# A change to a kernel

A Trainium2 kernel in raw Bass. Each change is traced through the code before it is run; then its result is given, and at the end why.

## The inputs

From the reference program:

~~~python
D_MODEL = 1024
BATCH = 1
SEQ = 512
DEPTH = 1
DEC_BATCH = 8
DEC_SEQ = 8
PAST_LEN = 2048
PAGE_SIZE = 128
ROPE_THETA = 500000.0
EPS = 1e-6
H_A = 8
HKV_A = 2
DH_A = 64
ROT_A = DH_A // 4
H_IDX = 4
D_IDX = 64
ROT_IDX = D_IDX // 4
TOPK_MAX = 256
H_B = 8
DN_B = 64
DR_B = 32
DV_B = 64
D_CQ = 384
D_C = 256
PEER_HEADS = 8
N_KEYS = 128
N_EXPERTS = N_KEYS * N_KEYS
D_KEY = 128
PEER_TOPK = 16
Q_BLOCK = 128
PEER_BLOCK = 128
IN_WIDTHS = (H_A * DH_A, HKV_A * DH_A, HKV_A * DH_A, H_IDX * D_IDX, D_IDX, H_IDX, D_CQ, D_C, DR_B)
IN_OFFSETS = tuple(sum(IN_WIDTHS[:i + 1]) for i in range(len(IN_WIDTHS) - 1))
D_IN = sum(IN_WIDTHS)
D_MIX = H_A * DH_A + H_B * DV_B
kernel_name = "hymba_dsa_mla_peer_step"
_drawn_inputs = setup_inputs
def setup_inputs(seed: int = 0) -> dict:
    key = jax.random.key(seed)
    ks = jax.random.split(key, 32)
    f32 = jnp.float32
    n_pages = PAST_LEN // PAGE_SIZE
    n_used = DEC_BATCH * n_pages
    n_phys = n_used + max(1, n_used // 4)
    def nrm(k, shape, scale=1.0):
        return jax.random.normal(k, shape, f32) * scale
    def gain(k, d):
        return 1.0 + 0.05 * jax.random.normal(k, (d,), f32)
    page_table = jax.random.permutation(ks[7], n_phys)[:n_used].reshape(DEC_BATCH, n_pages).astype(jnp.int32)
    return {
        'x_prompt': nrm(ks[0], (BATCH, SEQ, D_MODEL)),
        'x_sample': nrm(ks[1], (DEC_BATCH, DEC_SEQ, D_MODEL)),
        'cache_a_k': nrm(ks[2], (n_phys, PAGE_SIZE, HKV_A, DH_A)),
        'cache_a_v': nrm(ks[3], (n_phys, PAGE_SIZE, HKV_A, DH_A)),
        'cache_a_kidx': nrm(ks[4], (n_phys, PAGE_SIZE, D_IDX)),
        'cache_b_ckv': nrm(ks[5], (n_phys, PAGE_SIZE, D_C)),
        'cache_b_kpe': nrm(ks[6], (n_phys, PAGE_SIZE, DR_B)),
        'page_table': page_table,
        'g_norm_mix': gain(ks[8], D_MODEL),
        'w_in': nrm(ks[9], (D_MODEL, D_IN), D_MODEL ** -0.5),
        'g_q_a': gain(ks[10], DH_A),
        'g_k_a': gain(ks[11], DH_A),
        'g_k_idx': gain(ks[12], D_IDX),
        'g_cq': gain(ks[13], D_CQ),
        'w_uq': nrm(ks[14], (D_CQ, H_B * (DN_B + DR_B)), D_CQ ** -0.5),
        'g_ckv': gain(ks[15], D_C),
        'w_uk': nrm(ks[16], (D_C, H_B * DN_B), D_C ** -0.5),
        'w_uv': nrm(ks[17], (D_C, H_B * DV_B), D_C ** -0.5),
        'g_q_b': gain(ks[18], DN_B + DR_B),
        'g_k_b': gain(ks[19], DN_B + DR_B),
        'w_out': nrm(ks[20], (D_MIX, D_MODEL), D_MIX ** -0.5),
        'g_norm_ffn': gain(ks[21], D_MODEL),
        'w_peer_q': nrm(ks[22], (D_MODEL, PEER_HEADS * D_KEY), D_MODEL ** -0.5),
        'peer_sub_keys': nrm(ks[23], (PEER_HEADS, 2, N_KEYS, D_KEY // 2), (D_KEY // 2) ** -0.5),
        'peer_u': nrm(ks[24], (N_EXPERTS, D_MODEL), D_MODEL ** -0.5),
        'peer_v': nrm(ks[25], (N_EXPERTS, D_MODEL), PEER_HEADS ** -0.5),
    }
def setup_inputs(seed=0):
    import zlib
    import numpy as np
    out = dict(_drawn_inputs(seed))
    spreads = {}
    factors = {'g_q_a': 3.614, 'g_cq': 3.957, 'g_q_b': 4.176, 'g_k_b': 3.906}
    for name, (base, spread) in spreads.items():
        noise = np.random.default_rng([zlib.crc32(name.encode()), seed]).standard_normal(out[name].shape)
        drawn = base * np.exp(spread * noise) if base else spread * noise
        out[name] = __import__('jax').numpy.asarray(drawn.astype(out[name].dtype))
    for name, factor in factors.items():
        out[name] = (out[name] * factor).astype(out[name].dtype)
    return out
~~~

## The kernel

This version passes the check below. Parts that the changes do not touch are left out, as marked.

~~~python
from contextlib import ExitStack
import concourse.bass as bass
from concourse import mybir
F32 = mybir.dt.float32
I32 = mybir.dt.int32
BF16 = mybir.dt.bfloat16
U32 = mybir.dt.uint32
ALU = mybir.AluOpType
ACT = mybir.ActivationFunctionType
AX = mybir.AxisListType.X
ds = bass.ds
P = 128
D = 1024
SEQ = 512
NB, NT = 8, 8
NTOK = NB * NT
# ... lines 17 to 21 left out
HI, DI = 4, 64
HB, DN, DR, DV = 8, 64, 32, 64
DQK = DN + DR
DCQ, DC = 384, 256
# ... lines 26 to 29 left out
KD = D // P
NTILE = SEQ // P + 1
# ... lines 32 to 42 left out
def program(nc, a, o):
    ctx = ExitStack()
    with ctx:
        def sb(name, shape, dt=F32):
            return ctx.enter_context(nc.sbuf_tensor(name, shape, dt))
        def sem(name):
            return ctx.enter_context(nc.semaphore(name))
        ident = sb("ident", [P, P])
# ... lines 51 to 53 left out
        rope_a = tables[:, SEQ + 384:SEQ + 384 + 16 * NTILE].rearrange("p (s t k) -> p s t k", s=2, t=NTILE)
        rope_b = tables[:, SEQ + 384 + 16 * NTILE:].rearrange("p (s t k) -> p s t k", s=2, t=NTILE)
        g_cols = sb("g_cols", [P, KD + DCQ // P])
# ... lines 57 to 61 left out
        stat = sb("stat", [P, 64])
        xall = sb("xall", [P, NTILE, D])
# ... lines 64 to 96 left out
        w_uq = work.view(DCQ // P, HB * DQK)
        cur = work.view(DIN)
        xn = work.view(D)
        xT = work.view(2, KD, P)
        cqT = work.view(DCQ // P, P)
# ... lines 102 to 104 left out
        cur_sq = [work.view(HA + KVA, DH), work.view(DI), vb[:, NTILE - 1, 0:DCQ], work.view(DC)]
        up_sq = cur[:, 0:2 * HB * DQK]
        ki2 = work.view(2 * DI)
# ... lines 108 to 112 left out
        HBUF_AT = SIZE - 2 * D
        ATT_END = KEPT_END + 11108
        att = Region(KEPT_END, ATT_END)
        s_cur = att.view(2, SEQ)
        P_CUR_AT = att.at
        p_cur = att.view(2, SEQ)
        pT = att.view(2, SEQ)
        o_blk = att.view(2, KD, P)
        assert KTOP_P == P and KTOP_S == 8 * 32
        sel = att.view(3, SEQ)
# ... lines 123 to 125 left out
        early = Region(OT_AT, OT_AT + 4 * D)
        relus = [None, Region(P_CUR_AT, P_CUR_AT + 2 * SEQ).view(HI, 2 * P), early.view(HI, 3 * P), early.view(HI, 4 * P)]
        hbuf = Region(HBUF_AT, HBUF_AT + D).view(D)
        ukT = Region(HBUF_AT, HBUF_AT + D).view(4, DC)
        sk = Region(HBUF_AT + D, SIZE).view(PH * 2, DK // 2)
        after = Region(ATT_END, HBUF_AT)
        g_ffn = after.view(D)
# ... lines 133 to 143 left out
        w_out = after.view(KD, D)
        X_END = 7816
        EXTRA = 6
        ring = [Region(X_END + r * D, KEPT_END).view(D) for r in range(EXTRA)]
        ring.append(tables[:, 0:D])
        ring.append(Region(HBUF_AT + D, SIZE).view(D))
        ring += [Region(W_OUT_PLACE + c * D, W_OUT_PLACE + KD * D).view(D) for c in range(KD)]
# ... lines 151 to 172 left out
        mixer = Region(X_END + EXTRA * D, KEPT_END)
# ... lines 174 to 211 left out
        w_q0 = [X.view(D), X.view(D), ring[0], ring[1], ring[2], ring[EXTRA + 1]]
# ... lines 213 to 221 left out
        h_now = ctx.enter_context(nc.psum_tensor("h_now", [P, D], F32))
        ps = [ctx.enter_context(nc.psum_tensor(f"ps{i}", [P, 512], F32)) if i not in (1, 4) else h_now[:, 512 * (i // 4):512 * (i // 4) + 512] for i in range(8)]
        ident_in = sem("ident_in")
        g_mix_in = sem("g_mix_in")
        const_in = sem("const_in")
        w_in_in = [sem(f"w_in_in{i}") for i in range(4)]
        x0_in = sem("x0_in")
        x_in = sem("x_in")
        weights_in = sem("weights_in")
        x_sum = sem("x_sum")
# ... lines 232 to 238 stand in the diff
        cur_mean = sem("cur_mean")
        cur_root = sem("cur_root")
        cur_normed = sem("cur_normed")
        cur_turned = sem("cur_turned")
        latents_ready = sem("latents_ready")
        up_done = sem("up_done")
        up_ready = sem("up_ready")
        up_mean = sem("up_mean")
        up_root = sem("up_root")
        up_normed = sem("up_normed")
        up_turned = sem("up_turned")
        tile_kept = sem("tile_kept")
        rows_out = sem("rows_out")
        rows_left = sem("rows_left")
        S = {n: sem(n) for n in (
# ... lines 254 to 263 left out
        landed = [sem(f"landed{r}") for r in range(NRING)]
# ... lines 265 to 287 left out
        SHARES = [(38, 54, 3, 4), (100, 160, 2, 3), (167, 184, 1, 2), (258, 275, 1, 2), (362, 480, 3, 5), (480, 496, 1, 2), (SEQ, STEPS, 1, 2)]
        def on_dve(m):
            k = m + LAG
            for k0, k1, part, whole in SHARES:
                if k0 <= k < k1:
                    return m < SEQ and m * part % whole < part
# ... lines 294 to 372 left out
        def unit(n):
# ... lines 374 to 378 left out
            g, c = i // 2, i % 2
            r = slice(64 * c, 64 * c + 64)
# ... lines 381 to 393 stand in the diff
            sp.dma_start(ones[:], a["c_ones"]).then_inc(const_in, 16)
            sp.dma_start(new_keys[:], a["c_new_keys"]).then_inc(const_in, 16)
# ... lines 396 to 398 left out
            def row(name, n):
                return a[name].rearrange("(o d) -> o d", o=1).broadcast_to([P, n])
            sp.dma_start(g_kidx[:], row("g_k_idx", DI)).then_inc(const_in, 16)
            sp.dma_start(g_ckv[:], row("g_ckv", DC)).then_inc(const_in, 16)
            sp.dma_start(g_qk[:, 0, :], row("g_q_b", DQK)).then_inc(const_in, 16)
# ... lines 404 to 409 stand in the diff
                    out = o[f"{dst}_{name}"]
                    rows = out[t * P:(t + 1) * P, :] if dst == "p" else out
# ... lines 412 to 417 stand in the diff
                sp.sem_inc(rows_left, 1)
            sp.wait_ge(cur_normed, NTILE)
# ... lines 420 to 422 left out
            def load_w_out(dst, c0, w, s):
                for k in range(KVA):
                    rows = a["w_out"][k * G * DH:(k + 1) * G * DH, c0:c0 + w].rearrange("(g d) n -> d g n", g=G)
                    sp.dma_start(dst[k * DH:(k + 1) * DH, 0:G, :], rows).then_inc(s, 16)
                sp.dma_start(dst[:, G:, :], a["w_out"][HA * DH:, c0:c0 + w].rearrange("(c p) n -> p c n", p=P)).then_inc(s, 16)
            def load_w_q0(c, s):
                sp.dma_start(w_q0[c % 6][:], a["w_peer_q"][c * P:(c + 1) * P, :]).then_inc(s, 16)
            sp.wait_ge(proj_done, 4 * NTILE)
            sp.dma_start(g_ffn[:], row("g_norm_ffn", D)).then_inc(S["g_ffn_in"], 16)
# ... lines 432 to 434 left out
            load_w_out(w_out, 0, D, S["w_out_in"])
# ... lines 436 to 477 left out
            def y_store(t):
# ... lines 479 to 481 left out
                dst = o["p_y"][t * P:(t + 1) * P, :] if t < NTILE - 1 else o["s_y"]
                sp.dma_start(dst, xall[0:P if t < NTILE - 1 else NTOK, t, :]).then_inc(S["y_out"], 16)
# ... lines 484 to 497 left out
        def _(pool):
            for c in range(KD):
                pool.dma_start(w_in[:, c, :], a["w_in"][c * P:(c + 1) * P, :]).then_inc(w_in_in[c // 2], 16)
# ... lines 501 to 567 left out
        def _(act):
            sc = nc.scalar.activation
            def x_square(t):
                sc(xn[:], xall[:, t, :], ACT.Square, accum_out=stat[:, 0:1]).then_inc(x_sum, 1)
# ... lines 572 to 590 stand in the diff
                for i in range(2):
                    sc(qbT[:, 4 * i:4 * i + 4, cols], ps[i][0:DQK, :].rearrange("p (g k) -> p g k", g=4), ACT.Copy)
                    last = sc(kbT[:, 4 * i:4 * i + 4, cols], ps[6 + i][0:DQK, :].rearrange("p (g k) -> p g k", g=4), ACT.Copy)
# ... lines 594 to 598 left out
                act.wait_ge(up_mean, t + 1)
                sc(stat[:, 32:48], stat[:, 32:48], ACT.Sqrt).then_inc(up_root, 1)
# ... lines 601 to 612 stand in the diff
                sc(ckvT[:], ps[6][:, 0:2 * P].rearrange("p (c k) -> p c k", c=2), ACT.Copy)
                sc(qaT[:, :, cols], ps[0][:].rearrange("p (g k) -> p g k", g=G), ACT.Copy)
# ... lines 615 to 620 left out
                qb2 = qb[:].rearrange("p h d -> p (h d)")
                sc(qb2[:, 0:512], ps[0][:], ACT.Copy)
# ... lines 623 to 630 stand in the diff
            def keep_latents_s():
                act.wait_ge(cur_turned, NTILE)
                for c in range(3):
                    sc(cqT[:, c, :], ps[6][:, c * P:c * P + P], ACT.Copy, scale=g_cols[:, KD + c:KD + c + 1])
# ... lines 635 to 637 left out
            def keep_up_s():
# ... lines 639 to 642 left out
                sc(qiT[:, :, S_COLS], ps[6][:, 256:512].rearrange("p (g k) -> p g k", g=2), ACT.Copy).then_inc(up_ready, 1)
# ... lines 644 to 646 left out
                    last = sc(qbT[:, 4 * i:4 * i + 4, S_COLS], ps[6 + i][0:DQK, :].rearrange("p (g k) -> p g k", g=4), ACT.Copy)
                last.then_inc(tile_kept, 1)
# ... lines 649 to 662 stand in the diff
            def keep_index(i):
                for h in range(HI):
# ... lines 665 to 706 left out
            def norm(t, junk):
                hold(act, S["mixed"], 2 * t + 2)
                sc(junk, xall[:, t, :], ACT.Square, accum_out=stat[:, 40:41]).then_inc(x_sum, 1)
# ... lines 710 to 734 left out
            for n in range(NU):
                blk, kind, nk, q, keys, values, chunk, col, scale = unit(n)
                act.wait_ge(S["biased"], n + 1)
                hold(act, S["p_turned"], n - 1)
                sc(p_cur[:, n % 2, 0:nk], s_cur[:, n % 2, 0:nk], ACT.Exp, scale=scale, bias=stat[:, 2 + n % 2:3 + n % 2],
# ... lines 740 to 804 left out
            def mixer_b(b):
# ... lines 806 to 830 left out
                sc(s_s[:], s_s[:], ACT.Exp, scale=DQK ** -0.5).then_inc(S["b_exped"], 1)
# ... lines 832 to 849 left out
            def index_rows():
                for q in range(5):
                    yield
                    act.wait_ge(S["i_rows"], q + 1)
                    src = ps[3 + 2 * (q % 2)][0:NTOK, :]
                    if q < 4:
                        in_order = i_row[0:NTOK, 0:PAST].rearrange("t (p j) -> t j p", j=PART)
                        sc(in_order[:, 4 * q:4 * q + 4, :], src.rearrange("t (j p) -> t j p", j=4), ACT.Copy).then_inc(S["i_kept"], 1)
                    else:
                        sc(i_row[0:NTOK, PAST:PAST + NT], src[:, 0:NT], ACT.Copy).then_inc(S["i_kept"], 1)
# ... lines 860 to 879 left out
            def mixer_a(b):
# ... lines 881 to 897 left out
                sc(sa_s[:], sa_s[:], ACT.Exp, scale=DH ** -0.5).then_inc(S["a_exped"], 1)
# ... lines 899 to 906 left out
            def latent():
# ... lines 908 to 913 left out
                act.drain()
# ... lines 915 to 927 left out
            for k in range(STEPS):
# ... lines 929 to 934 left out
                if 0 <= m < NCOLS:
# ... lines 936 to 939 left out
                    if not on_dve(m):
                        act.wait_ge(landed[r], landing["v", t, n])
                        sc(ring[r][:], ring[r][:], ACT.Copy, scale=wts[:, t % 2, n:n + 1]).then_inc(S["v_scaled"], 1)
# ... lines 943 to 947 left out
        def _(dve):
            v = nc.vector
            def settle():
                dve.drain()
            def rope(x, n, half, tab, t):
                shape = [P, n, half]
                cos = tab[:, 0, t:t + 1, :].broadcast_to(shape)
                sin = tab[:, 1, t:t + 1, :].broadcast_to(shape)
                x1, x2 = x[:, :, 0:half], x[:, :, half:2 * half]
                tmp = [rt[:, i, 0:n * half].rearrange("p (n k) -> p n k", n=n) for i in range(4)]
# ... lines 958 to 964 left out
                settle()
            def x_norm(t):
# ... lines 967 to 975 stand in the diff
                for sq, (c0, w) in zip(cur_sq, at_cols):
                    x = cur[:, c0:c0 + w]
# ... lines 978 to 986 left out
                v.tensor_scalar(stat[:, 27:28], stat[:, 27:28], 1.0 / DCQ, EPS, ALU.mult, ALU.add)
                v.tensor_scalar(stat[:, 28:29], stat[:, 28:29], 1.0 / DC, EPS, ALU.mult, ALU.add).then_inc(cur_mean, 1)
                dve.wait_ge(cur_root, t + 1)
                v.reciprocal(stat[:, 16:29], stat[:, 16:29])
                settle()
                heads = cur[:, 0:640].rearrange("p (h d) -> p h d", d=DH)
                v.tensor_tensor(heads, heads, stat[:, 16:26].unsqueeze(2).broadcast_to([P, 10, DH]), ALU.mult)
                v.tensor_scalar(cur[:, OCQ:OCQ + DCQ], cur[:, OCQ:OCQ + DCQ], stat[:, 27:28], None, ALU.mult)
# ... lines 995 to 998 left out
                v.tensor_tensor(heads[:, 0:HA], heads[:, 0:HA], g_heads[:, 0:1, :].broadcast_to([P, HA, DH]), ALU.mult)
                v.tensor_tensor(heads[:, HA:], heads[:, HA:], g_heads[:, 1:2, :].broadcast_to([P, KVA, DH]), ALU.mult)
# ... lines 1001 to 1003 left out
                rope(cur[:, OKPE:OKPE + DR].unsqueeze(1), 1, 16, rope_b, t)
                last = v.tensor_copy(ki2[:].rearrange("p (a d) -> p a d", a=2), cur[:, OKI:OKI + DI].unsqueeze(1).broadcast_to([P, 2, DI]))
                if t < NTILE - 1:
                    dve.wait_ge(tile_kept, t + 1)
                    last = v.tensor_copy(kb[:, :, DN:DQK], cur[:, OKPE:OKPE + DR].unsqueeze(1).broadcast_to([P, HB, DR]))
                last.then_inc(cur_normed, 1)
            def norm_up(t):
                dve.wait_ge(up_ready, t + 1)
# ... lines 1012 to 1022 left out
                v.reciprocal(stat[:, 32:32 + n], stat[:, 32:32 + n])
                settle()
                for i, x in reversed(list(enumerate(both))):
# ... lines 1026 to 1040 stand in the diff
            seen = [causal[:, 384 - i * P:384 - i * P + (i + 1) * P] for i in range(4)]
            def sum_index(i):
                dve.wait_ge(S["idx_relu"], HI * i)
# ... lines 1044 to 1048 left out
            def diagonals():
                for h in range(HI):
                    last = v.tensor_scalar(w_diag[0:NTOK, h, :], ident[0:NTOK, 0:NTOK], wi[0:NTOK, 4, h:h + 1], (HI * DI) ** -0.5, ALU.mult, ALU.mult)
                last.then_inc(S["w_diag"], 1)
            sum_index(1)
            def mix_add(t, banks):
                for j, bank in enumerate(banks):
                    dve.wait_ge(S["o_up"], 2 * t + 2 if t < 2 else 4 + KD)
                    x1 = xall[:, t, 512 * j:512 * j + 512]
                    v.tensor_tensor(x1, x1, ps[bank][:], ALU.add).then_inc(S["mixed"], 1)
            def norm(t):
                yield
                dve.wait_ge(x_sum, NTILE + t + 1)
                v.tensor_scalar(stat[:, 41:42], stat[:, 40:41], 1.0 / D, EPS, ALU.mult, ALU.add).then_inc(x_mean, 1)
# ... lines 1063 to 1065 left out
                v.reciprocal(stat[:, 43:44], stat[:, 42:43])
                settle()
                v.scalar_tensor_tensor(hbuf[:], xall[:, t, :], stat[:, 43:44], g_ffn[:], ALU.mult, ALU.mult).then_inc(S["h_row"], 1)
# ... lines 1069 to 1072 left out
            def out(n):
                blk, kind, nk, q, keys, values, chunk, col, scale = unit(n)
# ... lines 1075 to 1078 left out
            def invert(n):
                dve.wait_ge(S["exped"], n + 1)
                v.reciprocal(stat[:, 6 + n % 2:7 + n % 2], stat[:, 4 + n % 2:5 + n % 2])
# ... lines 1082 to 1085 left out
            def choose_experts(t, h0=0, h1=PH):
# ... lines 1087 to 1091 left out
                def top16(values, indices, scores, n):
                    half = n // 2
                    for x in range(n):
                        v.max(values(x)[:, 0:8], scores(x))
                        if x == half - 1:
# ... lines 1097 to 1099 left out
                    for x in range(n):
                        v.max_index(indices(x)[:, 0:8], values(x)[:, 0:8], scores(x))
                        if x == half - 1:
# ... lines 1103 to 1105 left out
                    for x in range(n):
                        v.match_replace(scores(x), values(x)[:, 0:8], scores(x), TAKEN)
                        if x == half - 1:
# ... lines 1109 to 1111 left out
                    for x in range(n):
                        v.max(values(x)[:, 8:16], scores(x))
                        if x == half - 1:
# ... lines 1115 to 1117 left out
                    for x in range(n):
                        v.max_index(indices(x)[:, 8:16], values(x)[:, 8:16], scores(x))
                        if x == half - 1:
# ... lines 1121 to 1125 left out
                for i0, i1, w, at in ((0, 4, TK, 0), (4, TK, 4, 4 * TK)):
                    n = i1 - i0
                    v.tensor_tensor(cand[:, h0:h1, at:at + n * w].rearrange("p h (i j) -> p h i j", i=n), sv[:, h0:h1, 0, i0:i1].unsqueeze(3).broadcast_to([P, heads, n, w]),
                                    sv[:, h0:h1, 1, 0:w].unsqueeze(2).broadcast_to([P, heads, n, w]), ALU.add)
# ... lines 1130 to 1152 left out
                for half in range(2):
                    place = cib[:, half, h0:h1].rearrange("p h k -> p (h k)").unsqueeze(2).broadcast_to([P, heads * TK, TK])
                    v.tensor_tensor(hot[:, h0 * TK:h1 * TK], place, iota16_b.unsqueeze(1).broadcast_to([P, heads * TK, TK]), ALU.is_equal)
# ... lines 1156 to 1158 left out
                    v.tensor_tensor(hot4, hot4, sif[:, h0:h1, half, :].unsqueeze(2).broadcast_to([P, heads, TK, TK]), ALU.mult)
                    settle()
                    yield
                    v.tensor_reduce(esel[:, half, h0:h1], hot4, AX, ALU.add)
# ... lines 1163 to 1166 left out
                v.tensor_tensor(cv[:, h0:h1], cv[:, h0:h1], m_gate[:, h0:h1].unsqueeze(2).broadcast_to([P, heads, TK]), ALU.subtract).then_inc(S["f_centered"], 1)
                yield
                v.scalar_tensor_tensor(experts[:, t, h0 * TK:h1 * TK].unsqueeze(1), esel[:, 0:1, h0:h1].rearrange("p a h k -> p a (h k)"), float(NK),
# ... lines 1170 to 1177 left out
                v.reciprocal(m_gate[:, h0:h1], m_gate[:, h0:h1])
                settle()
                v.tensor_tensor(gates[:, t, h0 * TK:h1 * TK].rearrange("p (h k) -> p h k", h=heads), cv[:, h0:h1], m_gate[:, h0:h1].unsqueeze(2).broadcast_to([P, heads, TK]), ALU.mult)
# ... lines 1181 to 1183 left out
            for n in range(NU):
                blk, kind, nk, q, keys, values, chunk, col, scale = unit(n)
# ... lines 1186 to 1190 left out
                v.tensor_scalar(stat[:, 2 + n % 2:3 + n % 2], stat[:, n % 2:n % 2 + 1], -scale, None, ALU.mult).then_inc(S["biased"], 1)
# ... lines 1192 to 1235 left out
            def mixer_b(b):
# ... lines 1237 to 1273 left out
                v.tensor_scalar(m_diag[0:NTOK, :], ident[0:NTOK, 0:NTOK], stat[0:NTOK, 20:21], None, ALU.mult).then_inc(S["bm_diag"], 1)
# ... lines 1275 to 1277 left out
                v.tensor_tensor(s_s[:], s_s[:], ps[2][:, P:P + NTOK].unsqueeze(1).broadcast_to([P, NPG + 1, NTOK]), ALU.subtract).then_inc(S["b_centered"], 1)
# ... lines 1279 to 1291 left out
            def index():
# ... lines 1293 to 1295 left out
                for b in range(NB):
# ... lines 1297 to 1301 left out
                    v.scalar_tensor_tensor(w_relu[:, NPG:, :], ps[5][:, 0:HI * NT].unsqueeze(1), 0.0, w, ALU.max, ALU.mult).then_inc(S["i_evac"], 1)
# ... lines 1303 to 1421 left out
            def mixer_a(b):
                for j in range(12):
                    for i, (g0, g1) in enumerate(((0, 8), (8, 16), (16, 17))):
                        if j == (5, 9, 11)[i]:
                            n = g1 - g0
                            dve.wait_ge(S["a_scored"], 3 * b + i + 1)
                            m = sel_s[:, g0:g1, b * NT:(b + 1) * NT].unsqueeze(2).broadcast_to([P, n, HA, NT])
# ... lines 1429 to 1438 left out
                v.tensor_scalar(a_diag[0:NTOK, :], ident[0:NTOK, 0:NTOK], stat[0:NTOK, 22:23], None, ALU.mult).then_inc(S["am_diag"], 1)
# ... lines 1440 to 1442 left out
                v.tensor_tensor(sa_s[:], sa_s[:], ps[5][:, 0:NTOK].unsqueeze(1).broadcast_to([P, NPG + 1, NTOK]), ALU.subtract).then_inc(S["a_centered"], 1)
# ... lines 1444 to 1450 left out
                v.reciprocal(stat[0:NTOK, 23:24], ps[3][0:NTOK, P:P + 1])
# ... lines 1452 to 1456 left out
            def mix_sample():
# ... lines 1458 to 1460 left out
                for j, bank in enumerate((3, 5)):
                    x1 = xall[:, NTILE - 1, 512 * j:512 * j + 512]
                    v.tensor_tensor(x1, x1, ps[bank][:], ALU.add).then_inc(S["mixed"], 1)
                yield
            def y_add(t):
# ... lines 1466 to 1468 left out
                for j, bank in enumerate((3, 5)):
                    n = P if t < NTILE - 1 else NTOK
                    x1 = xall[0:n, t, 512 * j:512 * j + 512]
# ... lines 1472 to 1482 left out
            for k in range(STEPS):
# ... lines 1484 to 1499 left out
                if 0 <= m < NCOLS and on_dve(m):
# ... lines 1501 to 1504 left out
                    v.scalar_tensor_tensor(xall[:, t, :], ring[r][:], wts[:, t % 2, n:n + 1], xall[:, t, :], ALU.mult, ALU.add).then_inc(S["v_mixed"], 1)
# ... lines 1506 to 1514 left out
            v.tensor_tensor(accT[:, :, 0:NTOK], accT[:, :, 0:NTOK], accT[:, :, NTOK:2 * NTOK], ALU.add).then_inc(S["accT_s"], 1)
            all_of(y_add(NTILE - 1))
# ... lines 1517 to 1530 stand in the diff
                for c in range(k0, k1):
                    last = te.matmul(ps[2 + i][:, 0:w], xT[:, t % 2, c, :], w_in[:, c, c0:c0 + w], start=(c == 0), stop=(c == KD - 1))
                if k1 == KD:
                    last.then_inc(proj_done, 1)
            def turn_cur(t):
                pe.wait_ge(cur_normed, t + 1)
                pe.wait_ge(tile_kept, t + 1)
                for g in range(G):
                    te.transpose(ps[0][:, g * P:(g + 1) * P], cur[:, g * P:(g + 1) * P], ident[:])
                te.transpose(ps[1][:, 0:P], cur[:, OKA:OKA + P], ident[:])
                for c in range(3):
                    te.transpose(ps[1][:, (c + 1) * P:(c + 2) * P], cur[:, OCQ + c * P:OCQ + (c + 1) * P], ident[:])
                for c in range(2):
                    te.transpose(ps[6][:, c * P:(c + 1) * P], cur[:, OCKV + c * P:OCKV + (c + 1) * P], ident[:])
                te.transpose(ps[6][:, 2 * P:3 * P], ki2[:], ident[:])
                for c in range(2):
                    last = te.transpose(ps[7][:, c * P:(c + 1) * P], cur[:, OQI + c * P:OQI + (c + 1) * P], ident[:])
                last.then_inc(cur_turned, 1)
            def up(t):
# ... lines 1550 to 1555 left out
                    te.matmul(ps[6][:], ckvT[:, c, :], w_uk[:, c, :], start=(c == 0), stop=(c == 1))
                for c in range(2):
                    last = te.matmul(ps[7][:], ckvT[:, c, :], w_uv[:, c, :], start=(c == 0), stop=(c == 1))
# ... lines 1559 to 1566 stand in the diff
                    last = te.transpose(ps[6 + h // 4][0:DQK, (h % 4) * P:(h % 4 + 1) * P], kb[:, h, :], ident[:])
                last.then_inc(up_turned, 1)
            def project(t):
                pe.wait_ge(xT_ready, t + 2)
                project_group(t + 1, 0)
                if t:
                    turn_qk(t - 1)
                project_group(t + 1, 1)
                turn_cur(t)
# ... lines 1576 to 1584 stand in the diff
                pe.wait_ge(tile_kept, NTILE)
                for c in range(3):
                    te.transpose(ps[6][:, c * P:(c + 1) * P], cur[:, OCQ + c * P:OCQ + (c + 1) * P], ident[:])
                te.transpose(ps[6][:, 3 * P:], ki2[:], ident[:])
                for g in range(G):
                    last = te.transpose(ps[7][:, g * P:(g + 1) * P], cur[:, g * P:(g + 1) * P], ident[:])
                last.then_inc(cur_turned, 1)
            def up_s():
# ... lines 1593 to 1597 left out
                for c in range(2):
                    last = te.transpose(ps[6][:, 256 + c * P:256 + (c + 1) * P], cur[:, OQI + c * P:OQI + (c + 1) * P], ident[:])
                last.then_inc(up_done, 1)
            def turn_q_s():
                pe.wait_ge(up_normed, NTILE)
# ... lines 1603 to 1609 stand in the diff
                for i, (c0, w) in enumerate(group_cols(DIN)):
# ... lines 1611 to 1619 stand in the diff
                for h in range(HI):
                    if i == 1:
                        pe.wait_ge(cur_ready, 4 * (NTILE - 1) + h + 1)
# ... lines 1623 to 1630 left out
            def prepare():
# ... lines 1632 to 1638 left out
                for i in range(2):
                    hold(pe, S["qabs_ready"], i)
                    for h in range(4):
                        for c in range(2):
                            last = te.transpose(ps[6 + h // 2][0:DN, (h % 2) * DC + c * P:(h % 2) * DC + (c + 1) * P], w_uk[:, c, (4 * i + h) * DN:(4 * i + h + 1) * DN], ident[:])
# ... lines 1644 to 1656 left out
                for h in range(PH):
                    last = te.transpose(ps[6 + h // 4][:, (h % 4) * P:(h % 4 + 1) * P], sk[:, 2 * h:2 * h + 2, :].rearrange("p a d -> p (a d)"), ident[:])
                last.then_inc(S["sk_turned"], 1)
            def score(n):
                blk, kind, nk, q, keys, values, chunk, col, scale = unit(n)
                te.matmul(ps[n % 2][:, 0:nk], q, keys, start=True, stop=True).then_inc(S["scored"], 1)
            def attend(n):
                blk, kind, nk, q, keys, values, chunk, col, scale = unit(n)
# ... lines 1665 to 1669 left out
            def turn_o(blk):
# ... lines 1671 to 1678 left out
                for c in range(KD):
                    last = te.transpose(ps[6 + c // 4][:, (c % 4) * P:(c % 4 + 1) * P], o_blk[:, blk % 2, c, :], ident[:])
# ... lines 1681 to 1697 left out
            def score_keys(j, bank):
                for x in range(4):
                    h, half = 4 * (j // 2) + x, j % 2
                    r = slice(64 * half, 64 * half + 64)
                    last = te.matmul(ps[bank][:, x * P:(x + 1) * P], qpT[r, h, :], skT[r, h, :], start=True, stop=True)
                last.then_inc(S["routed"], 1)
            def first_route():
                pe.wait_ge(S["h_row"], 1)
                pe.wait_ge(S["oT_ready"], 3)
                for c in range(KD):
                    last = te.transpose(ps[6 + c // 4][:, (c % 4) * P:(c % 4 + 1) * P], hbuf[:, c * P:(c + 1) * P], ident[:])
# ... lines 1709 to 1735 left out
            for n in range(NU):
# ... lines 1737 to 1739 left out
                for k in range(blk + 1):
                    last = te.transpose(ps[2 + n % 2][:, k * P:(k + 1) * P], p_cur[:, n % 2, k * P:(k + 1) * P], ident[:])
# ... lines 1742 to 1762 left out
            def route(t, packed=False):
# ... lines 1764 to 1766 left out
                for c in range(KD):
                    last = te.transpose(ps[3 + 2 * (c // 4)][:, (c % 4) * P:(c % 4 + 1) * P], hbuf[:, c * P:(c + 1) * P], ident[:])
# ... lines 1769 to 1793 left out
            def mixer_b(b):
                n0 = (NPG + 1) * b
                cols = slice(b * NT, (b + 1) * NT)
                for q in range(NPG + 4):
# ... lines 1798 to 1801 left out
                    if 0 <= g <= NPG:
                        dst = ps[0][:, 3 * P:3 * P + NTOK].rearrange("p (h t) -> p h t", h=HB)
# ... lines 1804 to 1829 left out
                te.transpose(ps[2][0:NTOK, 0:P], m_s[:], ident[:]).then_inc(S["bm_turned"], 1)
# ... lines 1831 to 1852 left out
            def index():
                for b in range(NB):
# ... lines 1855 to 1865 left out
                    for g in range(NPG + 1):
                        dst = (ps[3][:, g * 32:g * 32 + 32] if g < NPG else ps[5][:, 0:32]).rearrange("p (h t) -> p h t", h=HI)
# ... lines 1868 to 1872 left out
            def index_rows():
                pe.wait_ge(S["i_summed"], NB)
                for q, (g0, n) in enumerate(group_cols(NPG + 1, 4)):
                    hold(pe, S["i_kept"], q - 1)
                    for g in range(n):
                        last = te.transpose(ps[3 + 2 * (q % 2)][0:NTOK, g * P:(g + 1) * P], i_all[:, g0 + g, :], ident[:])
# ... lines 1879 to 1881 left out
            def chosen_keys():
# ... lines 1883 to 1886 left out
                for q in range(2):
                    for g in range(8):
                        last = te.transpose(ps[3 + 2 * q][:, g * NTOK:(g + 1) * NTOK], i_row[0:NTOK, (8 * q + g) * P:(8 * q + g + 1) * P], ident[0:NTOK, 0:NTOK])
# ... lines 1890 to 1892 left out
                te.transpose(ps[3][0:NT, 0:NTOK], news_of(), ident[0:NTOK, 0:NTOK]).then_inc(S["i_back"], 1)
# ... lines 1894 to 1897 left out
            def mixer_a(b):
# ... lines 1899 to 1901 left out
                for q in range(6):
# ... lines 1903 to 1914 left out
                    if q < 5:
# ... lines 1916 to 1920 left out
                        for g in range(n):
                            last = te.transpose(ps[3][:, g * P:(g + 1) * P], k_s[:, g0 + g, :], ident[:])
# ... lines 1923 to 1927 left out
                te.transpose(ps[3][0:NTOK, 0:P], a_m[:], ident[:]).then_inc(S["am_turned"], 1)
# ... lines 1929 to 1946 left out
                te.transpose(ps[5][:, 0:NTOK], oa_s[0:NTOK, :], ident[0:NTOK, 0:NTOK]).then_inc(S["ao_turned"], 1)
# ... lines 1948 to 1969 left out
            def y_turn(t):
# ... lines 1971 to 1982 left out
                for c in range(KD):
                    last = te.transpose(ps[3 + 2 * (c // 4)][0:n, (c % 4) * P:(c % 4 + 1) * P], accT[:, c, 0:n], ident[:])
# ... lines 1985 to 1993 left out
            for k in range(STEPS):
                m = k - LAG - 1
                if 0 <= m < NCOLS and not on_dve(m):
# ... lines 1997 to 2005 left out
                    for c in range(KD):
                        last = te.matmul(ps[6 + c // 4][:, (c % 4) * P:(c % 4 + 1) * P], ring[r][:, c * P:(c + 1) * P], ident[:], is_transpose=True,
# ... lines 2008 to 2012 left out
_INS = ["x_prompt", "x_sample", "cache_a_k", "cache_a_v", "cache_a_kidx", "cache_b_ckv", "cache_b_kpe", "page_table",
        "g_norm_mix", "w_in", "g_q_a", "g_k_a", "g_k_idx", "g_cq", "w_uq", "g_ckv", "w_uk", "w_uv", "g_q_b", "g_k_b",
        "w_out", "g_norm_ffn", "w_peer_q", "peer_sub_keys", "peer_u", "peer_v"]
_OUTS = [("p_y", (SEQ, D)), ("s_y", (NTOK, D)),
         ("p_a_k", (SEQ, 128)), ("p_a_v", (SEQ, 128)), ("p_a_kidx", (SEQ, DI)), ("p_b_ckv", (SEQ, DC)), ("p_b_kpe", (SEQ, DR)),
         ("s_a_k", (NTOK, 128)), ("s_a_v", (NTOK, 128)), ("s_a_kidx", (NTOK, DI)), ("s_b_ckv", (NTOK, DC)), ("s_b_kpe", (NTOK, DR))]
_SHAPES = [(1, SEQ, D), (NB, NT, D), (1, SEQ, KVA, DH), (1, SEQ, KVA, DH), (1, SEQ, DI), (1, SEQ, DC), (1, SEQ, DR),
           (NB, NT, KVA, DH), (NB, NT, KVA, DH), (NB, NT, DI), (NB, NT, DC), (NB, NT, DR)]
def shape_constants():
# ... lines 2022 to 2024 left out
    pos[:NTILE - 1] = np.arange(SEQ, dtype=f).reshape(NTILE - 1, P)
    pos[NTILE - 1, :NTOK] = np.tile(PAST + np.arange(NT, dtype=f), NB)
    def rope(n_rot):
        half = n_rot // 2
        inv = (f(THETA) ** (-np.arange(half, dtype=f) * f(2.0) / f(n_rot))).astype(f)
        ang = (pos[:, :, None] * inv[None, None, :]).astype(f)
        tab = np.stack([np.cos(ang), np.sin(ang)]).astype(f)
        return np.ascontiguousarray(tab.transpose(2, 0, 1, 3))
    j = np.arange(SEQ + 384)[None, :] - 384
# ... lines 2034 to 2037 left out
    return {"c_ones": np.ones((P, P), f), "c_new_keys": new_keys, "c_new_rows": new_rows, "c_eighth": (np.arange(P) % (PAGE // 16)).astype(f).reshape(P, 1), "c_iota16": np.tile(np.arange(TK, dtype=f), (P, 1)),
            "c_ident": np.eye(P, dtype=f), "c_rope_a": rope(16), "c_rope_b": rope(32), "c_causal": causal}
def kernel(**inputs):
    import numpy as _np
# ... lines 2042 to 2044 left out
    nc = _bacc.Bacc("TRN2", target_bir_lowering=False, num_devices=1)
    arrays, aps = {}, {}
# ... lines 2047 to 2052 stand in the diff
    outs = {n: nc.dram_tensor("out_" + n, s, _mybir.dt.float32, kind="ExternalOutput").ap() for n, s in _OUTS}
    program(nc, aps, outs)
    r = _run(nc, [{"in_" + n: x for n, x in arrays.items()}], core_ids=[0]).results[0]
    return tuple(r["out_" + n].reshape(s) for (n, _), s in zip(_OUTS, _SHAPES))
~~~

## The check

Each version is built for the chip and then run in the instruction-level simulator with its race detector on. The run must end, and the outputs must be finite and agree with the reference within bounds. A version can fail by a data race, a semaphore race, a deadlock, NaN or inf, wrong values, a read of memory that it has not written, or a refusal by the build. The simulator fills memory that was never written with NaN and refuses most reads of bytes that still belong to an earlier tile. The race detector takes semaphore waits and drains, with what follows from them, as order. Queue order serves between TensorE's matmuls and transposes, except in the row-tile case below; on another engine it does not order a compute instruction's write after an earlier compute instruction's read, whatever the distance. It also counts as data races, when nothing orders them, two engines on one PSUM bank and 32-partition quadrant, reads included; two matmuls from different row tiles of one tiling mode into one bank and quadrant; and two Pool instructions in which different Q7 cores both read or both write the same 16 partitions, the cores being counted from each operand's start partition. A wait on an engine's compute instruction covers its earlier compute instructions. Most reads of SBUF or PSUM bytes last written under another tensor's name are refused, padding included.

## Change 1, to the kernel above

~~~diff
--- before.py
+++ after.py
@@ -232,7 +232,7 @@
         x_mean = sem("x_mean")
         x_root = sem("x_root")
         x_normed = sem("x_normed")
-        x_turned = sem("x_turned")
+        xT_in = sem("xT_in")
         xT_ready = sem("xT_ready")
         proj_done = sem("proj_done")
         cur_ready = sem("cur_ready")
@@ -381,13 +381,13 @@
             return blk, kind, nk, qaT[r, g, rows], kaT[r, 0:nk], [va[:, k, c * DH:(c + 1) * DH] for k in range(blk + 1)], g, 64 * c, DH ** -0.5
         @block.sync
         def _(sp):
+            def load_xT(t):
+                sp.dma_start(xT[:, t % 2, :, :].rearrange("p c k -> p (c k)"), a["x_turned"][t * P:(t + 1) * P, :]).then_inc(xT_in, 16)
+            load_xT(0)
+            sp.dma_start(g_cols[:, 0:KD], a["g_norm_mix"]).then_inc(g_mix_in, 16)
+            sp.dma_start(g_cols[:, KD:], a["g_cq"]).then_inc(g_mix_in, 16)
             sp.dma_start(xall[:, 0, :], a["x_prompt"][0, 0:P, :]).then_inc(x0_in, 16)
             sp.dma_start(ident[:], a["c_ident"]).then_inc(ident_in, 16)
-            sp.dma_start(ki2[0:KD, :], a["g_norm_mix"].rearrange("(c p) -> c p", p=P)).then_inc(g_mix_in, 16)
-            sp.dma_start(ki2[KD:KD + DCQ // P, :], a["g_cq"].rearrange("(c p) -> c p", p=P)).then_inc(g_mix_in, 16)
-            sp.dma_start(xall[:, 1:4, :], a["x_prompt"][:, P:, :].rearrange("a (t p) d -> p (a t) d", p=P)).then_inc(x_in, 16)
-            for half in range(2):
-                sp.dma_start(xall[NTOK * half:NTOK * (half + 1), 4, :], a["x_sample"].rearrange("a t d -> (a t) d")).then_inc(x_in, 16)
             sp.dma_start(rope_a[:], a["c_rope_a"]).then_inc(const_in, 16)
             sp.dma_start(rope_b[:], a["c_rope_b"]).then_inc(const_in, 16)
             sp.dma_start(causal[:], a["c_causal"]).then_inc(const_in, 16)
@@ -404,6 +404,13 @@
             sp.dma_start(g_qk[:, 1, :], row("g_k_b", DQK)).then_inc(const_in, 16)
             sp.dma_start(g_heads[:, 0, :], row("g_q_a", DH)).then_inc(const_in, 16)
             sp.dma_start(g_heads[:, 1, :], row("g_k_a", DH)).then_inc(const_in, 16)
+            sp.wait_ge(w_in_in[2], 32)
+            sp.wait_ge(xT_ready, 1)
+            load_xT(1)
+            sp.wait_ge(w_in_in[3], 32)
+            sp.dma_start(xall[:, 1:4, :], a["x_prompt"][:, P:, :].rearrange("a (t p) d -> p (a t) d", p=P)).then_inc(x_in, 16)
+            for half in range(2):
+                sp.dma_start(xall[NTOK * half:NTOK * (half + 1), 4, :], a["x_sample"].rearrange("a t d -> (a t) d")).then_inc(x_in, 16)
             def store(t, dst):
                 n = P if dst == "p" else NTOK
                 for name, c0, w in (("a_k", OKA, 128), ("a_v", OVA, 128), ("a_kidx", OKI, DI), ("b_ckv", OCKV, DC), ("b_kpe", OKPE, DR)):
@@ -412,6 +419,10 @@
                     sp.dma_start(rows, cur[0:n, c0:c0 + w]).then_inc(rows_out, 16)
             sp.sem_inc(rows_left, 1)
             for t in range(NTILE - 1):
+                if t + 2 < NTILE:
+                    sp.wait_ge(proj_done, 4 * (t + 1))
+                    sp.wait_ge(xT_ready, t + 2)
+                    load_xT(t + 2)
                 sp.wait_ge(cur_normed, t + 1)
                 store(t, "p")
                 sp.wait_ge(rows_out, 16 * 5 * (t + 1))
@@ -572,19 +583,15 @@
             def x_scale(t):
                 act.wait_ge(x_mean, t + 1)
                 sc(stat[:, 2:3], stat[:, 1:2], ACT.Sqrt).then_inc(x_root, 1)
-            def keep_x(t):
-                act.wait_ge(x_turned, t + 1)
-                for c in range(KD):
-                    last = sc(xT[:, t % 2, c, :], ps[c // 4][:, (c % 4) * P:(c % 4 + 1) * P], ACT.Copy, scale=g_cols[:, c:c + 1])
-                last.then_inc(xT_ready, 1)
             def keep_projected(t):
+                act.wait_ge(x_normed, t + 1)
                 for i, (c0, w) in enumerate(group_cols(DIN)):
                     act.wait_ge(proj_done, 4 * t + i + 1)
                     src, dst = ps[2 + i][:, 0:w], cur[:, c0:c0 + w]
                     if i == 0:
                         src = src.rearrange("p (k g d) -> p k g d", k=KVA, g=G)
                         dst = dst.rearrange("p (g k d) -> p k g d", k=KVA, g=G)
-                    sc(dst, src, ACT.Copy).then_inc(cur_ready, 1)
+                    sc(dst, src, ACT.Copy, scale=stat[:, 56 + t:57 + t]).then_inc(cur_ready, 1)
             def keep_qk(t):
                 cols = slice(t * P, (t + 1) * P)
                 act.wait_ge(up_turned, t + 1)
@@ -601,12 +608,12 @@
             def project(t):
                 cols = slice(t * P, (t + 1) * P)
                 root_cur(t)
-                if t + 2 < NTILE:
-                    x_square(t + 2)
+                if t == 0:
+                    act.wait_ge(x_in, 48)
+                x_square(t + 1)
                 if t:
                     keep_qk(t - 1)
-                if t + 2 < NTILE:
-                    x_scale(t + 2)
+                x_scale(t + 1)
                 act.wait_ge(cur_turned, t + 1)
                 for c in range(3):
                     sc(cqT[:, c, :], ps[1][:, P + c * P:2 * P + c * P], ACT.Copy, scale=g_cols[:, KD + c:KD + c + 1])
@@ -623,8 +630,6 @@
                 sc(qb2[:, 512:768], ps[1][:, 0:256], ACT.Copy)
                 sc(kb[:, :, 0:DN], ps[6][:].rearrange("p (h d) -> p h d", h=HB), ACT.Copy)
                 sc(vb[:, t, :], ps[7][:], ACT.Copy).then_inc(up_ready, 1)
-                if t + 2 < NTILE:
-                    keep_x(t + 2)
                 root_up(t)
                 keep_projected(t + 1)
             S_COLS = slice(SAMP, SAMP + P)
@@ -649,14 +654,7 @@
             act.wait_ge(x0_in, 16)
             x_square(0)
             x_scale(0)
-            act.wait_ge(g_mix_in, 33)
-            sc(g_cols[:], ps[7][:, 0:KD + DCQ // P], ACT.Copy)
-            act.drain()
-            keep_x(0)
-            act.wait_ge(x_in, 48)
-            x_square(1)
-            x_scale(1)
-            keep_x(1)
+            act.wait_ge(g_mix_in, 32)
             keep_projected(0)
             for t in range(NTILE - 1):
                 project(t)
@@ -967,9 +965,10 @@
                 dve.wait_ge(x_sum, t + 1)
                 v.tensor_scalar(stat[:, 1:2], stat[:, 0:1], 1.0 / D, EPS, ALU.mult, ALU.add).then_inc(x_mean, 1)
                 dve.wait_ge(x_root, t + 1)
-                v.reciprocal(stat[:, 3:4], stat[:, 2:3])
-                settle()
-                v.tensor_scalar(xn[:], xall[:, t, :], stat[:, 3:4], None, ALU.mult).then_inc(x_normed, 1)
+                v.reciprocal(stat[:, 56 + t:57 + t], stat[:, 2:3]).then_inc(x_normed, 1)
+            def scale_x(t):
+                dve.wait_ge(xT_in, 16 * (t + 1))
+                v.tensor_tensor(xT[:, t % 2, :, :], xT[:, t % 2, :, :], g_cols[:, 0:KD].unsqueeze(2).broadcast_to([P, KD, P]), ALU.mult).then_inc(xT_ready, 1)
             def norm_cur(t):
                 dve.wait_ge(cur_ready, 4 * (t + 1))
                 at_cols = ((0, 640), (OKI, DI), (OCQ, DCQ), (OCKV, DC))
@@ -1026,15 +1025,17 @@
                     v.tensor_tensor(x[:], x[:], stat[:, 32 + HB * i:40 + HB * i].unsqueeze(2).broadcast_to([P, HB, DQK]), ALU.mult)
                 settle()
                 v.tensor_tensor(qb[:], qb[:], g_qk[:, 0:1, :].broadcast_to([P, HB, DQK]), ALU.mult).then_inc(up_normed, 1)
+            dve.wait_ge(g_mix_in, 32)
+            scale_x(0)
             x_norm(0)
-            dve.wait_ge(x_turned, 1)
-            x_norm(1)
+            scale_x(1)
             dve.wait_ge(const_in, NCONST)
             v.tensor_tensor(g_qk[:, 0, :], g_qk[:, 0, :], g_qk[:, 1, :], ALU.mult).then_inc(tile_kept, 1)
             for t in range(NTILE - 1):
                 norm_cur(t)
+                x_norm(t + 1)
                 if t + 2 < NTILE:
-                    x_norm(t + 2)
+                    scale_x(t + 2)
                 norm_up(t)
             norm_cur(NTILE - 1)
             rows = [sel[:, i - 1, 0:(i + 1) * P] for i in range(1, 4)]
@@ -1517,14 +1518,6 @@
         @block.tensor
         def _(pe):
             te = nc.tensor
-            pe.wait_ge(ident_in, 16)
-            pe.wait_ge(g_mix_in, 32)
-            te.transpose(ps[7][:, 0:KD + DCQ // P], ki2[0:KD + DCQ // P, :], ident[0:KD + DCQ // P, 0:KD + DCQ // P]).then_inc(g_mix_in, 1)
-            def turn_x(t):
-                pe.wait_ge(x_normed, t + 1)
-                for c in range(KD):
-                    last = te.transpose(ps[c // 4][:, (c % 4) * P:(c % 4 + 1) * P], xn[:, c * P:(c + 1) * P], ident[:])
-                last.then_inc(x_turned, 1)
             def project_group(t, i, k0=0, k1=KD):
                 c0, w = group_cols(DIN)[i]
                 pe.wait_ge(cur_ready, 4 * (t - 1) + i + 1)
@@ -1559,8 +1552,6 @@
                 last.then_inc(up_done, 1)
             def turn_qk(t):
                 pe.wait_ge(up_normed, t + 1)
-                if t + 2 < NTILE:
-                    pe.wait_ge(xT_ready, t + 3)
                 for h in range(HB):
                     te.transpose(ps[h // 4][0:DQK, (h % 4) * P:(h % 4 + 1) * P], qb[:, h, :], ident[:])
                 for h in range(HB):
@@ -1576,9 +1567,6 @@
                 project_group(t + 1, 2, 0, KD // 2)
                 up(t)
                 project_group(t + 1, 2, KD // 2, KD)
-                if t + 2 < NTILE:
-                    pe.wait_ge(up_ready, t + 1)
-                    turn_x(t + 2)
                 project_group(t + 1, 3)
             def turn_cur_s():
                 pe.wait_ge(cur_normed, NTILE)
@@ -1603,7 +1591,6 @@
                 for h in range(HB):
                     last = te.transpose(ps[6 + h // 4][0:DQK, (h % 4) * P:(h % 4 + 1) * P], qb[:, h, :], ident[:])
                 last.then_inc(up_turned, 1)
-            turn_x(0)
             pe.wait_ge(xT_ready, 1)
             for c in range(KD):
                 pe.wait_ge(w_in_in[c // 2], 32)
@@ -1611,9 +1598,8 @@
                     last = te.matmul(ps[2 + i][:, 0:w], xT[:, 0, c, :], w_in[:, c, c0:c0 + w], start=(c == 0), stop=(c == KD - 1))
                     if c == KD - 1:
                         last.then_inc(proj_done, 1)
-                if c == KD - 3:
-                    turn_x(1)
             pe.wait_ge(weights_in, 48)
+            pe.wait_ge(ident_in, 16)
             for t in range(NTILE - 1):
                 project(t)
             def score_index(i):
@@ -2047,6 +2033,10 @@
     for name in _INS:
         arrays[name] = _np.ascontiguousarray(inputs[name])
     arrays["page_table"] = _np.ascontiguousarray(_np.repeat(arrays["page_table"].T, P // NPG, axis=0))
+    x = _np.concatenate([arrays["x_prompt"].reshape(SEQ, D), arrays["x_sample"].reshape(NTOK, D), arrays["x_sample"].reshape(NTOK, D)])
+    arrays["x_turned"] = _np.ascontiguousarray(x.reshape(NTILE, P, KD, P).transpose(0, 3, 2, 1)).reshape(NTILE * P, D)
+    for name in ("g_norm_mix", "g_cq"):
+        arrays[name] = _np.ascontiguousarray(arrays[name].reshape(-1, P).T)
     arrays.update(shape_constants())
     for name, x in arrays.items():
         aps[name] = nc.dram_tensor("in_" + name, x.shape, _mybir.dt.from_np(x.dtype), kind="ExternalInput").ap()
~~~

### Trace

1. The diff in order.
 - Semaphore `x_turned` goes and `xT_in` comes.
 - SP gets `load_xT`, direct loads of `g_cols`, and later `xall` loads behind `w_in_in` waits.
 - SP's tile loop gets waits on `proj_done` and `xT_ready`, then `load_xT(t + 2)`.
 - ACT loses `keep_x`. `keep_projected` waits on `x_normed` and scales by `stat[:, 56 + t]`. `project` squares tile t+1 instead of t+2.
 - ACT's start-up loses the `ps[7]` copy.
 - DVE's `x_norm` ends at a reciprocal into `stat[:, 56 + t]`. `scale_x` multiplies `xT` by the gains.
 - PE loses the gain transpose, `turn_x`, and waits on `xT_ready`, `up_ready` and `g_mix_in`. `ident_in` is awaited later.
 - The host builds `x_turned` and transposed gains.

2. Host layout. The rows are 512+64+64 = 640. `reshape(5, 128, 8, 128)` is (t, token, c, feature), and `transpose(0, 3, 2, 1)` gives (t, feature, c, token). Rows t*128..t*128+127 of a 640×1024 array therefore land as `xT[feature, slot, c, token]`, as the matmul `xT[:, t % 2, c, :]` needs. The gains become [128, 8] and [128, 3], which fit `g_cols[:, 0:KD]` and `g_cols[:, KD:]`. The sample tile holds its 64 rows twice, as `xall[:, 4]` does.

3. Arithmetic. Before, x·rstd·g was projected. Now x·g is projected and each token row of the output is multiplied by rstd. Tokens are on the output's partitions, so `scale=stat[:, 56 + t:57 + t]` is the right per-partition operand. The Trainium skill page on ScalarE allows a [128,1] scale. t reaches 4, column 60 of 64, in bounds. Printed users of `stat` in this phase take 0:3, 16:29 and 32:48, so none meets 56:61. Uses in omitted lines are not decidable here.

4. Are `x_norm`'s small columns ordered?
 - `stat[:, 0:1]`: ACT rewrites it in `x_square(t + 1)` after `x_scale(t)` waited for `x_mean` t+1, which DVE's reader increments.
 - `stat[:, 1:2]`: DVE rewrites it after `x_sum` t+2, which ACT increments after its Sqrt of tile t.
 - `stat[:, 2:3]`: ACT rewrites it after `x_mean` t+2, which follows the reciprocal of tile t.
 - `stat[:, 56 + t]`: ACT reads it behind `act.wait_ge(x_normed, t + 1)`.
 The removed `settle()` guarded only stat 3 into `xn`, and that use is gone. `xn` is now only the square's junk output, and successive writes are separated by the x_sum/x_mean exchange.

5. Did another DVE step lean on that `settle()`? `norm_cur(t)` ends by writing the rope part of `kb`, and `norm_up(t)` uses `kb`. Between them `norm_up` waits for `up_ready` t+1. ACT raises it after `cur_turned`, which PE raises after `cur_normed` t+1, attached to that `kb` copy. The chain closes it. `g_qk`'s product carries `tile_kept`, which PE awaits in `turn_cur(0)`, so the same chain covers it.

6. The `xT` slots.
 - Loads 0 and 1 take slots 0 and 1. `load_xT(1)` waits for `xT_ready` 1, so load 0 has landed before `xT_in` can move again.
 - Loop t=0: `proj_done` 4 and `xT_ready` 2, then load 2 into slot 0. PE's tile 0 has four increments on its c=7 matmuls, the last being its last read.
 - t=1: `proj_done` 8, `xT_ready` 3, load 3 into slot 1.
 - t=2: `proj_done` 12, `xT_ready` 4, load 4 into slot 0. At t=3 there is none.
 Each `xT_ready` k implies `xT_in` 16k was reached, so no two loads share the semaphore in flight. This satisfies the DMA page's warning on counts filled by a later DMA. DVE reads after `xT_in` 16(t+1) and PE after `xT_ready`. `scale_x` runs for 0, 1, 2, 3, 4, giving five increments. PE's last wait is `xT_ready` 5 in `project(3)`.

7. Gains. Two DMAs share `g_mix_in`, and both ACT and DVE wait for the full 32. `ki2` is no longer loaded, and DVE writes it whole before `turn_cur` reads it. The `scale_x` broadcast of `g_cols` is [P, 8, 128], fp32, all in SBUF, legal for VectorE.

8. Can start-up hang? SP waits for `w_in_in[2]`, fed by Pool's own loop, then `xT_ready` 1, which needs only load 0, the gains and DVE, all issued earlier. The constants are issued before these waits, so `NCONST` is met. ACT's `project(0)` waits for `x_in` 48, issued after `w_in_in[3]`. PE's tile 0 needs only `w_in` and `xT`. No edge goes back.

9. Middle trip, t=1.
 - ACT: `root_cur(1)`, `x_square(2)`, `keep_qk(0)`, `x_scale(2)` waiting for `x_mean` 3.
 - DVE reaches `x_norm(2)` after `norm_cur(1)`, which waits for `tile_kept` 2 from `keep_qk(0)`. That needs `up_turned` 1.
 - PE reaches `turn_qk(0)` after `xT_ready` 3 and group (2,0). `scale_x(2)` ran in DVE's trip 0, before `norm_up(0)`, and depends on load 2, issued after `proj_done` 4.
 - DVE then waits in `scale_x(3)` for load 3, which needs `proj_done` 8. PE's `project(0)` ends with that increment; its group 3 waits only for `cur_ready` 4, and its `up(0)` depends on ACT's trip 0, already past. SP reaches trip 1 after storing tile 0, whose `cur_normed` 1 is raised.
 The question of a cycle closes.

10. Last trip, t=3. ACT squares tile 4 and DVE runs `x_norm(4)` with no `scale_x`. `x_sum` ends at 5, matching the later wait `NTILE + t + 1`. `keep_projected(4)` waits for `x_normed` 5. Attention later rewrites stat 0 to 3. ACT's `cur_ready`, following the `x_normed` wait and awaited in `norm_cur(4)`, orders that.

11. PSUM. With `turn_x` gone, `ps[0]` and `ps[1]` pass from `up(t)` to ACT's `qb2` copies, then to `turn_qk(t)`, which waits for `up_normed` t+1 behind `up_ready`. The `kb` and `vb` copies from 6 and 7 precede the same increment. `turn_cur(t)` waits for `tile_kept` t+1, after `keep_qk(t-1)` read all four banks. The deleted `xT_ready` t+3 wait guarded only `keep_x`'s reads. At t=0 no bank among 0, 1, 6, 7 had a user.

12. `cur`. `keep_projected(t + 1)` overwrites it after `cur_turned` t+1 and after `root_up` waited for `up_mean`. The guard on `rows_left` is in omitted lines. SP's new waits before each store depend on tile t's projection and `scale_x(t+1)`, both earlier than `cur_normed` t+1, so they cannot hold `rows_left` in a cycle.

13. `ident` is awaited before the first transpose in `project(0)`, since the tile 0 matmuls do not use it. DVE's later use is ordered through PE. `xall` reaches DVE through ACT's `x0_in`/`x_in` waits and `x_sum`.

14. Forecast: no fault is found in the printed lines. The riskiest new access is load t+2 over a slot of `xT` that PE reads, closed by `sp.wait_ge(proj_done, 4 * (t + 1))`. The remaining doubt is a hidden user of stat 56 to 60 or an omitted wait. A pass is expected.

Verdict before the run: it passes the check (chance of passing: 88 in 100).

### Result

The version passed the check. It also gave the right result on a Trainium2 chip.

## Why change 1 passed

A near version failed with a semaphore race:

~~~text
SemaphoreRace: DVE (I-8298) waits for semaphore $114 xT_in >= 32, which can be met by SP (I-73) (incremented it to 32) and also by SP (I-80) (incremented it to 48): on hardware the wait may pass after either.
~~~

From that version to this one:

~~~diff
--- before.py
+++ after.py
@@ -422,4 +422,5 @@
                 if t + 2 < NTILE:
                     sp.wait_ge(proj_done, 4 * (t + 1))
+                    sp.wait_ge(xT_ready, t + 2)
                     load_xT(t + 2)
                 sp.wait_ge(cur_normed, t + 1)
~~~

`xT_in` is one semaphore for all five `xT` loads, and `scale_x(t)` waits for `16 * (t + 1)` on it. Load t+2 must therefore not start until DVE's wait for load t+1 has passed or load t+1 has made its own increment.

In SP's first trip, `sp.wait_ge(proj_done, 4 * (t + 1))` asks for 4. PE's tile 0 gives that after `xT_ready` 1 and the `w_in` loads. It frees slot 0 but says nothing of `scale_x(1)`, which DVE reaches only after `x_norm(0)` and its exchange with ACT.

The near version had only that wait. Load 2 could raise `xT_in` to 48 while DVE's wait for 32 still stood, with nothing to order it after load 1's increment either, and the message names those increments, to 32 and to 48.

Here `sp.wait_ge(xT_ready, t + 2)` asks for 2 first. Only the multiply in `scale_x(1)` gives that, behind the wait for 32. Later trips ask for 3 and 4 in the same way. `load_xT(1)` has its own `sp.wait_ge(xT_ready, 1)`.

The rule comes from the message. The DMA page gives the hazard on the chip: with two DMAs in flight on one semaphore, the later one's early engine increments can fill the count before the earlier has landed.

The trace in hindsight. The forecast was right. Step 6 decided it: it runs `xT_ready` 2, 3 and 4 before loads 2, 3 and 4 and concludes that "no two loads share the semaphore in flight", which is the near version's fault.

Step 14 names load t+2 but closes it with `proj_done` alone. That line protects PE's read of the slot; the `xT_in` count rests on `xT_ready`.

Step 12 is false in "SP's new waits before each store": they stand under `if t + 2 < NTILE`, so t = 0, 1, 2 have them and t = 3 does not. Its conclusion stands.

Steps 3 and 12 rested on left-out lines, for other users of `stat` columns 56 to 60 and for the `rows_left` guard. The pass settles both doubts for the check.

To carry over. Where several DMA loads into alternating buffers count on one semaphore and the consumer waits for each load's count in turn, check that each load is issued only after the consumer's wait for the previous count has passed or after the previous load has made its full increment; a wait showing that the buffer slot is free need not show either.
